# A change to a kernel

A Trainium2 kernel in raw Bass. Each change is traced through the code before it is run; then its result is given, and at the end why.

## The inputs

From the reference program:

~~~python
D_MODEL = 1024
BATCH = 1
SEQ = 256
DEPTH = 2
CTX_LEN = 256
GRID_W = 64
N_MIXERS = 2
N_LAYERS_A = (DEPTH + 1) // 2
N_LAYERS_B = DEPTH // 2
BRANCH_WIDTH = D_MODEL
DA_HEAD_DIM = 64
DA_HEADS = BRANCH_WIDTH // (2 * DA_HEAD_DIM)
DA_QK_WIDTH = DA_HEADS * 2 * DA_HEAD_DIM
DA_IN_WIDTH = 2 * DA_QK_WIDTH + 2 * BRANCH_WIDTH
GQ_HEAD_DIM = 128
GQ_HEADS = BRANCH_WIDTH // GQ_HEAD_DIM
GQ_KV_HEADS = 2
GQ_Q_WIDTH = GQ_HEADS * GQ_HEAD_DIM
GQ_KV_WIDTH = GQ_KV_HEADS * GQ_HEAD_DIM
GQ_IN_WIDTH = GQ_Q_WIDTH + 2 * GQ_KV_WIDTH + BRANCH_WIDTH
ROPE_THETA = 10000.0
Q_BLOCK = 128
NORM_EPS = 1e-6
DEPTH_2 = 1
CHUNK = 64
HEAD_DIM = 64
MIX_WIDTH = D_MODEL
A_WIDTH = MIX_WIDTH // 2
B_WIDTH = MIX_WIDTH - A_WIDTH
A_HEADS = A_WIDTH // HEAD_DIM
B_HEADS = B_WIDTH // HEAD_DIM
KV_LATENT = 128
IDX_HEADS = 4
IDX_DIM = 32
TOPK_MAX = 256
NUM_BUCKETS = 32
MAX_DISTANCE = 128
ROPE_BASE = 10000.0
RMS_EPS = 1e-6
GN_EPS = 1e-5
IN_WIDTH = sum(IN_SIZES)
_drawn_inputs = setup_inputs
def setup_inputs(seed=0):
    out = dict(first_inputs(seed))
    for name, value in second_inputs(seed + 1).items():
        if name != "x":
            out[name + "_2"] = value
    return out
def setup_inputs(seed=0):
    import zlib
    import numpy as np
    out = dict(_drawn_inputs(seed))
    spreads = {}
    factors = {'b_qk_g': 3.729,
     'q_norm_w_2': 8.0,
     'k_norm_w_2': 8.0,
     'kv_norm_w_2': 8.0,
     'rel_bias_2': 14.674,
     'ret_gn_w_2': 103.063,
     'ret_gn_b_2': 93.225,
     'norm2_w_2': 13.773}
    for name, (base, spread) in spreads.items():
        noise = np.random.default_rng([zlib.crc32(name.encode()), seed]).standard_normal(out[name].shape)
        drawn = base * np.exp(spread * noise) if base else spread * noise
        out[name] = __import__('jax').numpy.asarray(drawn.astype(out[name].dtype))
    for name, factor in factors.items():
        out[name] = (out[name] * factor).astype(out[name].dtype)
    return out
~~~

## The kernel

This version passes the check below. Parts that the changes do not touch are left out, as marked.

~~~python
import math
from contextlib import ExitStack
import concourse.bass as bass
from concourse import mybir
F32 = mybir.dt.float32
F32R = mybir.dt.float32r
ALU = mybir.AluOpType
ACTF = mybir.ActivationFunctionType
AX_X = mybir.AxisListType.X
P = 128
D = 1024
KT = D // P
XT = 2
NT = 4
COLS = 512
HALF_KT = 4
RING = 3
RAW = 6
HEADS = 8
# ... lines 20 to 30 left out
FIRST, SECOND = range(HALF_KT), range(HALF_KT, KT)
class Sequence:
    def __init__(self, moved):
        self.moved, self.count, self.last = moved, {}, None
    def note(self, ins, sem):
        self.count[sem.name] = self.count.get(sem.name, 0) + 1
        self.last = (sem, self.count[sem.name])
    def freed(self, ins, name):
        self.last = self.moved(name)
# ... lines 40 to 55 left out
    for stage, chunks in (("out0", 2), ("in1", 5), ("out1", 2), ("in2", 6), ("out2", 2)):
# ... lines 57 to 81 left out
def banks_plan():
    order = {b: [] for b in range(8)}
    place = {}
    def put(name, bank):
        place[name] = (bank, len(order[bank]))
        order[bank].append(name)
    turn = [0]
    def gemm_unit(stage, c, t):
        put((stage, c, t), turn[0] % 2)
        turn[0] += 1
    def units(stage, chunks):
# ... lines 93 to 95 left out
    def norm(stage, ks=range(KT)):
        for k in ks:
            put((stage, k), 2 + k % 4)
    def to_feature(stage, tiles):
        for t in tiles:
            for h in range(2):
                put((stage, t, h), 2 + (2 * t + h) % 4)
    put(("silu",), 7)
    put(("cols",), 7)
    for n, c in enumerate(ADA0_ORDER[0:2]):
        put(("ada0", c, 0), n)
# ... lines 107 to 113 stand in the diff
        put(("in0", 0, t), [0, 1, 6, 7][t])
    for c in range(6):
        for t in range(NT):
            if c:
# ... lines 118 to 126 left out
    for p in range(NT * HEADS):
        if p % HALF_KT == 0:
            gemm_unit("in0", *BESIDE_ATTENTION0[p][0:2])
        if p == 27:
            put(("turn_o0", 0, 0), 1)
            put(("turn_o0", 0, 1), 1)
# ... lines 133 to 139 left out
    to_feature("turn_o0", TILES0[1:])
    units("out0", range(1))
# ... lines 142 to 144 left out
    norm("norm1")
    units("in1", range(3))
# ... lines 147 to 152 left out
        put(("ada1", 4 + c, 0), 6 + c)
        put(("gate1", 0, c), 6 + c)
    for p in range(XT * HEADS):
        put(("s1", p), 2 + p % 2)
# ... lines 157 to 163 stand in the diff
    units("in2", range(6))
    for t in range(XT):
        put(("turn_c", t), 4 + t)
    for t in range(XT):
# ... lines 168 to 193 left out
    for n, bank in enumerate((0, 1, 0, 4)):
# ... lines 195 to 204 left out
def block_kernel(nc, a, out):
# ... lines 206 to 208 left out
    half_no = {key: g for g, key in enumerate(halves)}
    place = banks_plan()
    ctx = ExitStack()
    with ctx:
        def sb(name, shape, dt=F32):
            return ctx.enter_context(nc.sbuf_tensor(name, shape, dt))
        def sem(name):
            return ctx.enter_context(nc.semaphore(name))
# ... lines 217 to 225 left out
        qT = sb("qT", [P, HEADS, NT * P])
        kT = sb("kT", [P, HEADS, NT * P])
        vbuf = sb("vbuf", [P, NT, D])
        zbuf = sb("zbuf", [P, NT, D])
        gate0 = sb("gate0", [P, 2, D])
        sc = sb("sc", [P, 8, COLS])
# ... lines 232 to 291 left out
        psum = ctx.enter_context(nc.psum_tensor("psum", [P, 8, COLS], F32))
        toep_dram = nc.dram_tensor("toep_scratch", (HEADS, COLS), F32, kind="Internal").ap()
        landed = [sem(f"raw_landed{i}") for i in range(RAW)]
        ada0_landed = [sem(f"ada0_landed{i}") for i in range(8)]
        s_whi, s_wlo, s_wused = sem("w_hi_ready"), sem("w_lo_ready"), sem("w_first_half_used")
        s_adaused = sem("ada_first_half_used")
        full = [sem(f"bank{b}_full") for b in range(8)]
        free = [sem(f"bank{b}_free") for b in range(8)]
        s_v, s_a, s_g = sem("vector_seq"), sem("scalar_seq"), sem("pool_seq")
        s_cin, s_vec, s_sel = sem("c_in"), sem("vectors_in"), sem("selector_in")
        s_xin, s_ctxin, s_par, s_par1, s_par2 = sem("x_in"), sem("ctx_in"), sem("params_in"), sem("ada1_params_in"), sem("block2_in")
        s_cst = sem("cstat_ready")
        s_mod = sem("mod_rows_ready")
        s_silu = sem("silu_exp")
        s_silu_v = sem("silu_cols")
        s_xn, s_h, s_act = sem("xn_ready"), sem("act_hi_ready"), sem("act_ready")
        s_rot, s_attn = sem("rot_ready"), sem("attn_in_ready")
        s_mx, s_ex, s_comb, s_pt = sem("max_ready"), sem("exp_ready"), sem("probs_ready"), sem("probsT_ready")
        s_tanh, s_sq = sem("tanh_ready"), sem("square_sum_ready")
        s_powin, s_powout = sem("mean_ready"), sem("rstd_ready")
        s_tok = sem("gated_ready")
        s_rinv = sem("rinv_ready")
        s_lamin, s_lamout = sem("lambda_sums"), sem("lambda_exps")
        s_toep, s_toepw, s_toepr, s_idx = sem("toep_ready"), sem("toep_written"), sem("toep_read"), sem("idx_relu_ready")
        s_store = sem("stored")
        s_outr = sem("out_ready")
        s_yc = sem("centred")
        s_half = sem("minus_half")
        s_modx, s_psq = sem("x_modulated"), sem("product_square_sum_ready")
        s_mark, s_onehot = sem("taken_ready"), sem("onehot_in")
        s_xn1, s_modc = sem("xn1_ready"), sem("context_modulated")
        s_late, s_ka = sem("late_params_in"), sem("keys_normed")
        s_hsq = sem("head_square_sum_ready")
        s_res, s_yret = sem("residual_ready"), sem("retention_head_done")
        N_CIN, N_VEC, N_LATE = 3, 6, 10
        mrow0g = gate0[:, 0, :]
        def mod_rows(l, c):
            if l == 0:
# ... lines 330 to 333 left out
        ss_norm.update({("norm1", t): 4 + t for t in range(NT)})
# ... lines 335 to 337 left out
        ss_post.update({("out1", t): 20 + 2 * t for t in range(XT)})
# ... lines 339 to 377 left out
        for g, (stage, c, h) in enumerate(halves):
# ... lines 379 to 389 left out
        for n, (stage, c, h) in enumerate(loads):
# ... lines 391 to 393 left out
        for n, (stage, c, h) in enumerate(loads):
# ... lines 395 to 403 left out
        for stage, count in (("norm0", 8), ("turn_o0", 8), ("norm1", 8), ("norm1c", 8), ("turn_o1", 4), ("norm2", 8),
                             ("turn_o2", 4), ("norm3", 8), ("hidden", 2 * FFN_STEPS)):
# ... lines 406 to 431 left out
        def bank(name, n=COLS):
# ... lines 433 to 435 left out
        def _(sp):
# ... lines 437 to 448 left out
            def modulation(c):
                for h in range(2):
                    n = 2 * c + h
                    sp.dma_start(ada0_bufs[n], half_src("ada0", c, h)[0]).then_inc(ada0_landed[n], 16)
# ... lines 453 to 503 left out
        def tile_cols(t, n=1):
            return slice(t * P, (t + n) * P)
        def features1(stage, k):
            return sc[:, 4 + k % 4, 0:XT * P] if stage == "norm1" else v_flat[:, 2048 + XT * P * (k % 4):2048 + XT * P * (k % 4 + 1)]
        def query_rstd(p):
            t, h = divmod(p, HEADS)
            n0 = pow_at[("qk1", h // 4, t)][1] + h % 4
            return rstd[:, n0:n0 + 1]
# ... lines 512 to 518 stand in the diff
        NORM_COLS = {"norm2": C_N1, "norm3": C_N2}
        h_base, n = {}, 0
        for stage, count in (("norm0", 8), ("turn_o0", 8), ("norm1", 8), ("norm1c", 8), ("turn_o1", 4), ("norm2", 8),
                             ("turn_o2", 4), ("norm3", 8), ("hidden", 2 * FFN_STEPS)):
            h_base[stage] = n
            n += count
        act_base = {"norm0": 0, "norm1": 8, "norm1c": 16}
        act_of = {"in0": "norm0", "out0": "turn_o0", "in1": "norm1", "out1": "turn_o1", "in2": "norm2",
                  "out2": "turn_o2", "gu": "norm3"}
        tok_base = {"turn_o0": 0, "turn_o1": NT, "turn_o2": NT + XT}
        before_act = {"norm0": None, "turn_o0": "in0", "norm1": "out0", "turn_o1": "in1", "norm2": "out1",
                      "turn_o2": "in2", "norm3": "out2"}
# ... lines 531 to 537 left out
        z_first0, z_first1 = half_no[("in0", 6, 0)], half_no[("in1", 3, 0)]
# ... lines 539 to 546 left out
        def _(pe):
# ... lines 548 to 566 left out
            def gemm_unit(stage, c, t, ks=range(KT)):
                name = (stage, c, t)
                o = psum[:, place[name][0], :] if ks[0] else begin(name)
                g0 = half_no[(stage, c, 0)]
                n = half_width(halves[g0])
                for k in ks:
                    h, kk = divmod(k, HALF_KT)
                    if kk == 0:
                        pe.wait_ge(s_wlo, g0 + h + 1)
                    hi, lo = w_views(g0 + h)
                    act_ready(stage, c, t, k)
                    x_hi, x_lo = act_hi[:, k, tile_cols(t)], act_lo[:, k, tile_cols(t)]
                    pe.matmul(o[:, 0:n], x_hi, hi[:, kk, :], start=(k == 0), stop=False)
                    pe.matmul(o[:, 0:n], x_hi, lo[:, kk, :], start=False, stop=False)
                    mm = pe.matmul(o[:, 0:n], x_lo, hi[:, kk, :], start=False, stop=(k == KT - 1))
                    if k == HALF_KT - 1 and t == (gemm_tiles(stage, c)[-1] if stage != "gu" else XT - 1):
                        mm.then_inc(s_wused, 1)
                    elif k == KT - 1:
                        mm.then_inc(bank_full(name), 1)
# ... lines 586 to 619 left out
            def norm(stage, ks=range(KT)):
                tiles = norm_tiles[stage]
                if stage in ("norm1", "norm1c"):
                    pe.wait_ge(s_xn1, tiles[-1] + 1)
# ... lines 624 to 639 left out
            def to_feature(stage, tiles, src, parts=(0, 1)):
                for t in tiles:
                    pe.wait_ge(s_tok, tok_base[stage] + feature_no(stage, t) + 1)
                    for h in parts:
                        o = begin((stage, t, h))
                        for i in range(HALF_KT):
                            k = h * HALF_KT + i
                            mm = pe.transpose(o[:, tile_cols(i)], src[:, t, k * P:(k + 1) * P], ident[:])
                        mm.then_inc(bank_full((stage, t, h)), 1)
# ... lines 649 to 664 left out
            def ada0(c):
# ... lines 666 to 696 left out
            def scores0(p):
# ... lines 698 to 700 left out
                for s in range(2):
                    rows = slice(64 * s, 64 * s + 64)
                    o = begin(("s0", p, s))
                    pe.matmul(o[:, 0:n], qT[rows, h, tile_cols(t)], kT[rows, h, keys], start=True, stop=True).then_inc(bank_full(("s0", p, s)), 1)
            units = [(c, t) for c in range(6) for t in range(NT)]
# ... lines 706 to 730 left out
            for p in range(NT * HEADS):
# ... lines 732 to 735 left out
                c, t, ks = BESIDE_ATTENTION0[p]
# ... lines 737 to 746 left out
            to_feature("turn_o0", [1, 3], zbuf)
# ... lines 748 to 755 left out
            gemm_unit("out0", 1, 2, FIRST)
            gemm_unit("out0", 1, 3, FIRST)
            gemm_unit("out0", 1, 2, SECOND)
            norm("norm1", FIRST)
            gemm_unit("out0", 1, 3, SECOND)
            norm("norm1", SECOND)
            units = [(c, t) for c in range(3) for t in gemm_tiles("in1", c)]
            for n in range(len(units) + 2):
                if n < len(units):
# ... lines 765 to 770 stand in the diff
                if n < len(units) and units[n] in NORM_IN1:
# ... lines 772 to 777 stand in the diff
                t, h = divmod(p, HEADS)
                o = begin(("s1", p))
                pe.matmul(o, qT[:, h, tile_cols(t)], kT[:, h // 4, :], start=True, stop=True).then_inc(bank_full(("s1", p)), 1)
            def values1(p):
# ... lines 782 to 785 left out
                for i in range(NT):
                    mm = pe.matmul(o[:, 0:P], probs[:, tile_cols(i)], vbuf[:, i, tile_cols(h // 4)],
                                   start=(i == 0), stop=(i == NT - 1))
                mm.then_inc(bank_full(("pv1", p)), 1)
# ... lines 790 to 808 stand in the diff
            pe.matmul(o[0:HEADS, :], relb[:], onehot, start=True, stop=True).then_inc(bank_full(("bias",)), 1)
            norm("norm2")
            gemm_unit("in2", 0, 0)
            gemm_unit("in2", 0, 1)
# ... lines 813 to 981 left out
        def _(act):
            seq = Sequence(moved)
            done_halves = [0]
            def split_through(g):
                while done_halves[0] <= min(g, len(halves) - 1):
                    n = done_halves[0]
                    at, size = load_no[halves[n]], half_size(halves[n])
                    act.wait_ge(landed[at % RAW], landed_at[at])
                    if n >= RING:
                        act.wait_ge(*released[n - RING])
                    seq.note(act.activation(w_hi[:, n % RING, 0:size], raw[:, at % RAW, 0:size],
                                             ACTF.Copy).then_inc(s_whi, 1), s_whi)
                    done_halves[0] += 1
# ... lines 995 to 1003 left out
            def square_sum(name, src, dst_junk, accum=None):
                act.wait_ge(*seq.last)
                if accum is None:
                    ins = act.activation(dst_junk, src, ACTF.Square)
                else:
                    ins = act.activation(dst_junk, src, ACTF.Square, accum_out=accum)
                assert seq.count.get(s_sq.name, 0) == sq_no[name], name
                seq.note(ins.then_inc(s_sq, 1), s_sq)
# ... lines 1012 to 1034 left out
            def to_feature(stage, tiles, parts=(0, 1)):
                for t in tiles:
                    act.wait_ge(*finished(features_used(stage, t)))
                    for h in parts:
                        act.wait_ge(*finished((stage, t, h)))
                        ps = psum[:, place[(stage, t, h)][0], :].rearrange("p (k n) -> p k n", k=HALF_KT)
                        dst = act_hi[:, h * HALF_KT:(h + 1) * HALF_KT, tile_cols(t)]
                        if stage == "turn_o0":
                            ins = act.activation(dst, ps, ACTF.Identity, scale=cols[:, C_SUB:C_SUB + 1], bias=zero[:])
                        else:
                            ins = act.activation(dst, ps, ACTF.Copy)
                        seq.note(ins.then_inc(s_h, 1), s_h)
            def move(dst, name, n=COLS, scale=1.0, wait_for=None):
# ... lines 1048 to 1053 left out
                seq.freed(act.activation(dst, src, ACTF.Copy, scale=scale).then_inc(bank_free(name), 1), name)
            def tanh_half(dst, name, n=COLS):
                act.wait_ge(*finished(name))
                seq.note(act.activation(dst, psum[:, place[name][0], 0:n], ACTF.Tanh, scale=0.5).then_inc(s_tanh, 1), s_tanh)
# ... lines 1058 to 1064 left out
            seq.note(act.activation(silu_t[:, 1, :], silu_t[:, 0, :], ACTF.Tanh, scale=0.5).then_inc(s_silu, 1), s_silu)
# ... lines 1066 to 1127 left out
            def beside0(p):
                c, t, ks = BESIDE_ATTENTION0[p]
# ... lines 1130 to 1138 left out
            seq.note(act.activation(lam_s[:, 2:4], lam_s[:, 0:2], ACTF.Exp).then_inc(s_lamout, 1), s_lamout)
# ... lines 1140 to 1155 left out
            def out_unit(stage, c, t):
                name = (stage, c, t)
                act.wait_ge(*finished(name))
                ps = psum[:, place[name][0], :]
                if c == 0:
                    seq.note(act.activation(y_tok[:, t, 0:COLS], ps, ACTF.Copy).then_inc(s_a, 1), s_a)
# ... lines 1162 to 1172 left out
            def norm_square(stage, t, at):
                act.wait_ge(s_res, at + 1)
                square_sum((stage, t), xs[:, t, :], xn[:, t, :], ss[:, ss_norm[(stage, t)]:ss_norm[(stage, t)] + 1])
            run_chunk("out0", 0, unit_out0)
            def normed1(t):
                act.wait_ge(s_powout, pow_at[("norm1", t)][0] + 1)
                n0 = pow_at[("norm1", t)][1]
                act.activation(xn[:, t, :], xs[:, t, :], ACTF.Copy, scale=rstd[:, n0:n0 + 1]).then_inc(s_xn1, 1)
            def modulated1(stage, k):
# ... lines 1182 to 1186 left out
                ps = psum[:, place[name][0], XT * P * (s and k % 2):]
                ps = ps[:, 0:XT * P]
# ... lines 1189 to 1196 left out
                if s:
                    seq.note(ins.then_inc(s_modc, 1), s_modc)
# ... lines 1199 to 1204 left out
            norm_square("norm1", 1, 1)
            normed1(1)
            split_through(half_no[("in1", 0, 0)] + 1)
            out_unit("out0", 1, 2)
            for k in FIRST:
                modulated1("norm1", k)
            out_unit("out0", 1, 3)
            for k in SECOND:
                modulated1("norm1", k)
            split_through(half_no[("in1", 0, 0)] + 2)
            norm_square("norm1", 2, 2)
            units1 = [(c, t) for c in range(3) for t in gemm_tiles("in1", c)]
            unit_no = {u: n for n, u in enumerate(units1)}
            def move_turned1(name):
                _, c, t = name
                if c < 2:
                    move(qT[:, 4 * c:4 * c + 4, tile_cols(t)], name, scale=float(P) ** -0.5)
                else:
                    move(kT[:, 0:2, tile_cols(t)], name, n=256)
            def unit1(c, t):
# ... lines 1225 to 1246 stand in the diff
            for c in range(3):
                run_chunk("in1", c, unit1, ahead=4 if c else 3)
            for u in units1[-2:]:
                move_turned1(("turn1", *u))
            def exp1(p):
# ... lines 1252 to 1255 left out
                seq.freed(act.activation(sc[:, p % 2, :], psum[:, b, :], ACTF.Exp, scale=query_rstd(p), bias=nmax[:, p % 2, 0:1],
                                             accum_out=rsum[:, p % 2, 0:1]).then_inc(bank_free(("s1", p)), 1), ("s1", p))
            exp1(0)
            z_units1 = [(c, t) for c in (3, 4) for t in range(XT)]
            for p in range(XT * HEADS):
# ... lines 1261 to 1265 left out
                if p % 4 == 3:
                    c, t = z_units1[p // 4]
                    tanh_half(zbuf[:, t, (c - 3) * COLS:(c - 2) * COLS], ("in1", c, t))
                if p == 6:
# ... lines 1270 to 1277 stand in the diff
            split_through(half_no[("in2", 0, 0)] + 1)
            norm_square("norm2", 1, NT + 1)
            norm("norm2")
            split_through(half_no[("in2", 0, 0)] + 2)
            def split():
                split_through(done_halves[0])
            def small_parts(t):
                name = ("in2", 0, t)
                ps = psum[:, place[name][0], :]
                act.wait_ge(*finished(name))
                seq.note(act.activation(iq[:, t, :], ps[:, 128:256], ACTF.Copy).then_inc(s_a, 1), s_a)
                seq.note(act.activation(ik4[:, t, :].rearrange("p (r d) -> p r d", r=4),
                                         ps[:, 256:288].unsqueeze(1).broadcast_to((P, 4, 32)), ACTF.Copy).then_inc(s_a, 1), s_a)
                seq.note(act.activation(iw[:, t, :], ps[:, 288:292], ACTF.Copy, scale=0.5).then_inc(s_a, 1), s_a)
                square_sum(("lat", t), ps[:, 0:P], vecs[:], ss[:, ss_lat + t:ss_lat + t + 1])
            def queries(t):
                name = ("in2", 1, t)
                act.wait_ge(*finished(name))
                square_sum(("qa", t), psum[:, place[name][0], :], sc[:, 5 + t, :])
                move(qa_tok[:, t, :], name)
            def latent_parts(t):
# ... lines 1299 to 1301 left out
                seq.note(act.activation(cT[:, tile_cols(t)], tp[:, 0:P], ACTF.Copy,
                                         scale=cols[:, C_KV:C_KV + 1]).then_inc(s_a, 1), s_a)
                seq.note(act.activation(iqT[:, tile_cols(t)], tp[:, P:2 * P], ACTF.Copy).then_inc(s_a, 1), s_a)
                seq.freed(act.activation(ikT[:, tile_cols(t)], tp[:, 2 * P:3 * P], ACTF.Copy).then_inc(bank_free(nm), 1), nm)
# ... lines 1306 to 1342 left out
            def exp2(p):
                act.wait_ge(s_mx, (NT + XT) * HEADS + p + 1)
                for e in range(2):
                    v = sc[:, p % 2, 256 * e:256 * e + 256]
                    done = s_ex if e else s_a
                    seq.note(act.activation(v, v, ACTF.Exp, bias=nmax[:, p % 2, e:e + 1],
                                             accum_out=rsum[:, p % 2, e:e + 1]).then_inc(done, 1), done)
# ... lines 1350 to 1387 left out
            def gate_tanh(j, t):
# ... lines 1389 to 1391 left out
                seq.note(act.activation(sc[:, t, 0:256], psum[:, 4 + t, 0:256], ACTF.Tanh, scale=0.5).then_inc(s_tanh, 1), s_tanh)
            def hidden_hi(j):
                for t in range(XT):
                    act.wait_ge(*finished(("turn_h", j, t)))
                    if j >= 2:
                        act.wait_ge(*released[half_no[("down", j - 2, 0)]])
                    ps = psum[:, 6 + t, 0:256].rearrange("p (k n) -> p k n", k=2)
                    k = 2 * (j % 2)
                    seq.note(act.activation(act_hi[:, k:k + 2, tile_cols(XT + t)], ps, ACTF.Copy).then_inc(s_h, 1), s_h)
# ... lines 1401 to 1438 left out
        def _(dve):
            seq = Sequence(moved)
            done_halves = [0]
            def split_through(g):
                while done_halves[0] <= min(g, len(halves) - 1):
                    n = done_halves[0]
                    r = slice(0, half_size(halves[n]))
                    dve.wait_ge(s_whi, n + 1)
                    at = load_no[halves[n]] % RAW
                    seq.note(dve.tensor_tensor(w_lo[:, at, r], raw[:, at, r],
                                                w_hi[:, n % RING, r].bitcast(F32), ALU.subtract).then_inc(s_wlo, 1), s_wlo)
                    done_halves[0] += 1
# ... lines 1451 to 1498 left out
            def to_feature(stage, tiles, parts=(0, 1)):
                for t in tiles:
                    dve.wait_ge(*finished(features_used(stage, t)))
                    for h in parts:
                        name = (stage, t, h)
                        dve.wait_ge(s_h, h_base[stage] + 2 * feature_no(stage, t) + h + 1)
                        ps = psum[:, place[name][0], :].rearrange("p (k n) -> p k n", k=HALF_KT)
                        r = slice(h * HALF_KT, (h + 1) * HALF_KT)
                        lo, hi = act_lo[:, r, tile_cols(t)], act_hi[:, r, tile_cols(t)].bitcast(F32)
                        if stage == "turn_o0":
                            ins = dve.scalar_tensor_tensor(out=lo, in0=ps, scalar=cols[:, C_SUB:C_SUB + 1], in1=hi,
                                                           op0=ALU.mult, op1=ALU.subtract)
                        else:
                            ins = dve.tensor_tensor(lo, ps, hi, ALU.subtract)
                        seq.freed(ins.then_inc(bank_free(name), 1), name)
# ... lines 1514 to 1558 left out
            def mod_sums(l, c):
# ... lines 1560 to 1563 left out
                ps = psum[:, place[nm][0], 0:8].rearrange("p (k s) -> p k s", s=2)
# ... lines 1565 to 1588 left out
            def unit0(c, t):
                name = ("in0", c, t)
                if c < 4:
                    dve.wait_ge(*finished(name))
                    ps = psum[:, place[name][0], :]
# ... lines 1594 to 1596 left out
                    else:
                        seq.note(dve.tensor_copy(rot_buf(("turn0", c, t)), ps).then_inc(s_rot, 1), s_rot)
# ... lines 1599 to 1606 left out
            seq.note(dve.tensor_tensor(prod, pairs[:, :, 0, :], pairs[:, :, 1, :], ALU.mult).then_inc(s_v, 1), s_v)
# ... lines 1608 to 1612 left out
            seq.note(dve.tensor_scalar(neg_lambda, lam_s[:, 3:4], LAMBDA_INIT, lam_s[:, 2:3], ALU.subtract,
                                        ALU.subtract).then_inc(s_v, 1), s_v)
# ... lines 1615 to 1620 left out
            def comb0(p):
# ... lines 1622 to 1627 left out
                seq.note(dve.reciprocal(r[:, 0:2], rsum[:, p % 2, :]).then_inc(s_v, 1), s_v)
                dve.wait_ge(*seq.last)
                seq.note(dve.tensor_scalar(r[:, 2:3], r[:, 1:2], neg_lambda, rsum[:, p % 2, 0:1], ALU.mult, ALU.mult).then_inc(s_v, 1), s_v)
# ... lines 1631 to 1646 left out
            def gated(t):
# ... lines 1648 to 1650 left out
                for h in range(HEADS):
                    z = zbuf[:, t, tile_cols(h)]
                    done = s_tok if h == HEADS - 1 else s_v
                    seq.note(dve.scalar_tensor_tensor(out=z, in0=qT[:, h, tile_cols(t)], scalar=r[:, h:h + 1], in1=z,
                                                      op0=ALU.mult, op1=ALU.mult).then_inc(done, 1), done)
            def beside0(p):
                c, t, ks = BESIDE_ATTENTION0[p]
                if ks[-1] == KT - 1:
                    gate_z(zbuf[:, t, (c - 6) * COLS:(c - 5) * COLS], ("in0", c, t))
            seq.note(dve.tensor_tensor(qkn2[:, 1, :], qkn2[:, 1, :], qkn2[:, 0, :], ALU.mult).then_inc(s_v, 1), s_v)
# ... lines 1661 to 1683 left out
            def gates1(c):
# ... lines 1685 to 1690 left out
                seq.note(dve.tensor_tensor(gate1[:, r], gate1[:, r], k_flat[:, 2 * D + c * COLS:2 * D + (c + 1) * COLS], ALU.mult)
                         .then_inc(s_v, 1), s_v)
            def gates0(c):
# ... lines 1694 to 1700 left out
                for s in range(2):
                    dve.wait_ge(*seq.last)
                    seq.note(dve.tensor_tensor(gate0[:, s, r], sc[:, 2 * c + s, :], gate0[:, 1, r], ALU.mult).then_inc(s_v, 1), s_v)
            def post_mean(l, t):
# ... lines 1705 to 1707 left out
                seq.note(dve.tensor_tensor(y_tok[:, t, 0:COLS], y_tok[:, t, 0:COLS], gate[:, 0:COLS], ALU.mult).then_inc(s_v, 1), s_v)
# ... lines 1709 to 1711 left out
                seq.note(dve.tensor_tensor(ss[:, n0:n0 + 1], ss[:, n0:n0 + 1], ss[:, n0 + 1:n0 + 2], ALU.add).then_inc(s_v, 1), s_v)
# ... lines 1713 to 1720 left out
            def norm_mean(stage, t):
                squares((stage, t))
                n0 = ss_norm[(stage, t)]
                mean_power((stage, t), ss[:, n0:n0 + 1], 1, 1.0 / D)
# ... lines 1725 to 1736 left out
            def lo1(stage, k):
# ... lines 1738 to 1743 left out
                if s:
                    dve.wait_ge(s_modc, k + 1)
# ... lines 1746 to 1754 left out
            for t in range(XT):
                post_mean(0, t)
                residual(0, t)
                norm_mean("norm1", t)
            split_through(half_no[("in1", 0, 0)] + 1)
            for k in range(KT):
                lo1("norm1", k)
            post_mean(0, 2)
            residual(0, 2)
            split_through(half_no[("in1", 0, 0)] + 2)
            norm_mean("norm1", 2)
            rope_q = sc[:, 7, :].rearrange("p (w t s d) -> p w t s d", w=2, t=XT, s=2)
            for w in range(2):
                for s in range(2):
                    g = qk_g[:, 0, 64 * (s ^ w):64 * (s ^ w) + 64]
                    seq.note(dve.tensor_tensor(rope_q[:, w, :, s, :], rope_b[:, w], g.unsqueeze(1).broadcast_to((P, XT, 64)),
                                               ALU.mult).then_inc(s_v, 1), s_v)
            units1 = [(c, t) for c in range(3) for t in gemm_tiles("in1", c)]
            unit_no = {u: n for n, u in enumerate(units1)}
            def unit1(c, t):
# ... lines 1775 to 1780 stand in the diff
                seq.note(dve.tensor_reduce(ss[:, n0:n0 + w], sc[:, 5 + n % 2, 0:w * P].rearrange("p (h d) -> p h d", d=P),
                                            AX_X, ALU.add).then_inc(s_v, 1), s_v)
                dve.wait_ge(*seq.last)
                mean_power(key, ss[:, n0:n0 + w], w, 1.0 / P)
                nm = ("turn1", c, t)
                rot_free(nm)
                if c < 2:
                    rope(psum[:, place[name][0], :], (rope_q[:, 0, t], rope_q[:, 1, t]), w, 64, rot_buf(nm), name)
# ... lines 1789 to 1796 stand in the diff
                r, buf = rs(key), sc[:, 5 + n % 2, w * P:2 * w * P] if t < XT else rot_buf(nm)
                for h in range(w):
                    ins = dve.scalar_tensor_tensor(out=buf[:, tile_cols(h)], in0=psum[:, place[name][0], tile_cols(h)],
                                                   scalar=r[:, h:h + 1], in1=qk_g[:, 1, :],
                                                   op0=ALU.mult, op1=ALU.mult)
                    if h == w - 1:
                        seq.freed(ins.then_inc(bank_free(name), 1), name)
                    else:
                        seq.note(ins.then_inc(s_v, 1), s_v)
# ... lines 1806 to 1815 left out
            def max1(p):
# ... lines 1817 to 1821 left out
                seq.note(dve.tensor_reduce(m, psum[:, b, :], AX_X, ALU.max, negate=True).then_inc(s_v, 1), s_v)
                dve.wait_ge(*seq.last)
                seq.note(dve.tensor_scalar(m, m, query_rstd(p), None, ALU.mult).then_inc(s_mx, 1), s_mx)
            def out1(p):
                t, h = divmod(p, HEADS)
# ... lines 1827 to 1832 stand in the diff
            for p in range(XT * HEADS):
                if p + 1 < XT * HEADS:
                    max1(p + 1)
                dve.wait_ge(*moved(("s1", p)))
                dve.wait_ge(*seq.last)
                seq.note(dve.reciprocal(rinv[:, p % 2, 0:1], rsum[:, p % 2, 0:1]).then_inc(s_rinv, 1), s_rinv)
                if p:
                    out1(p - 1)
                if p % 4 == 3:
                    c, t = z_units1[p // 4]
                    gate_z(zbuf[:, t, (c - 3) * COLS:(c - 2) * COLS], ("in1", c, t))
                if p == 7:
# ... lines 1845 to 1858 stand in the diff
            residual_steps(1, range(XT), XT + 1)
            split_through(half_no[("in2", 0, 0)] + 1)
            dve.wait_ge(*finished(("bias",)))
            seq.note(dve.tensor_copy(toep, psum[0:HEADS, place[("bias",)][0], :]).then_inc(s_toep, 1), s_toep)
            free_bank(("bias",))
            norm_lo("norm2")
            split_through(half_no[("in2", 0, 0)] + 2)
            def split():
                split_through(done_halves[0])
# ... lines 1868 to 1873 left out
            def query_means(t):
                squares(("qa", t))
                n0 = 120 + 8 * t
                seq.note(dve.tensor_reduce(ss[:, n0:n0 + 8], sc[:, 5 + t, :].rearrange("p (h d) -> p h d", d=64),
                                            AX_X, ALU.add).then_inc(s_v, 1), s_v)
# ... lines 1879 to 1885 left out
            def keys2(t):
# ... lines 1887 to 1891 left out
                seq.note(dve.tensor_copy(va[:, t, :], lp[:, 64:128]).then_inc(s_v, 1), s_v)
                r = rs(("ka", t))
                seq.note(dve.scalar_tensor_tensor(out=ka2[:, t, 0:64], in0=lp[:, 0:64], scalar=r, in1=qkn2[:, 1, :],
                                                   op0=ALU.mult, op1=ALU.mult).then_inc(s_v, 1), s_v)
# ... lines 1896 to 1898 left out
            def index_scores(t):
                acc = score[:, t, :]
                for i in range(4):
                    dve.wait_ge(*moved(("idx", t, i)))
                    r = relus[:, t, i, :]
                    if i:
                        dve.wait_ge(*seq.last)
                        seq.note(dve.scalar_tensor_tensor(out=acc, in0=r, scalar=iw[:, t, i:i + 1], in1=acc,
                                                           op0=ALU.mult, op1=ALU.add).then_inc(s_v, 1), s_v)
                    else:
                        seq.note(dve.tensor_scalar(acc, r, iw[:, t, 0:1], None, ALU.mult).then_inc(s_v, 1), s_v)
                dve.wait_ge(*seq.last)
                for half in range(2):
                    limit = t * P + 64 * (half + 1)
                    if limit < 256:
                        seq.note(dve.memset(score[64 * half:64 * half + 64, t, limit:256], INADMISSIBLE).then_inc(s_v, 1), s_v)
            def top(t, first, last):
                acc = score[:, t, :]
                for _ in range(first, last):
                    dve.wait_ge(*seq.last)
                    seq.note(dve.max(best, acc).then_inc(s_v, 1), s_v)
                    dve.wait_ge(*seq.last)
                    seq.note(dve.match_replace(acc, best, acc, LOWEST).then_inc(s_v, 1), s_v)
# ... lines 1922 to 1925 left out
            def decayed(h):
# ... lines 1927 to 1930 left out
                ps = psum[:, place[nm][0], :]
                m = sc[:, 4 + h % 2, :]
                seq.note(dve.tensor_tensor(m[:, 0:256], ps[:, 0:256], decay[:, h, :], ALU.mult).then_inc(s_v, 1), s_v)
                seq.freed(dve.tensor_tensor(m[:, 256:384], ps[:, 256:384], decay[:, h, 0:P], ALU.mult).then_inc(bank_free(nm), 1), nm)
            def centred(t):
# ... lines 1936 to 1940 left out
                seq.note(dve.tensor_reduce(ss[:, n0:n0 + 8], y, AX_X, ALU.add).then_inc(s_v, 1), s_v)
                dve.wait_ge(*seq.last)
                seq.note(dve.tensor_scalar(ss[:, n0:n0 + 8], ss[:, n0:n0 + 8], 1.0 / 64, None, ALU.mult).then_inc(s_v, 1), s_v)
# ... lines 1944 to 1961 left out
            def out2(p):
                t, hp = divmod(p, 4)
                dve.wait_ge(s_ex, p + 1)
                seq.note(dve.reciprocal(rinv[:, p % 2, 0:2], rsum[:, p % 2, :]).then_inc(s_v, 1), s_v)
                dve.wait_ge(*seq.last)
                dve.wait_ge(*finished(("pv2", p)))
                ps = psum[:, place[("pv2", p)][0], 0:P].rearrange("p (e d) -> p e d", e=2)
# ... lines 1969 to 1971 left out
            def group_mean(t):
                squares(("gn", t))
                n0 = 140 + 16 * t + 8
                seq.note(dve.tensor_reduce(ss[:, n0:n0 + 8], sc[:, 6 + t, :].rearrange("p (h d) -> p h d", d=64), AX_X, ALU.add).then_inc(s_v, 1), s_v)
                dve.wait_ge(*seq.last)
                mean_power(("gn", t), ss[:, n0:n0 + 8], 8, 1.0 / 64, GN_EPS)
            def group_norm(t, first, last):
                yc = sc[:, 4 + t, :].rearrange("p (h d) -> p h d", d=64)
                flat = sc[:, 4 + t, :]
                for i in range(first, last):
                    dve.wait_ge(*seq.last)
                    if i == 0:
                        seq.note(dve.tensor_tensor(yc, yc, rs(("gn", t)).unsqueeze(2).broadcast_to((P, 8, 64)), ALU.mult).then_inc(s_v, 1), s_v)
                    elif i == 1:
                        seq.note(dve.tensor_tensor(flat, flat, gn_wb[:, 0, :], ALU.mult).then_inc(s_v, 1), s_v)
                    elif i == 2:
                        seq.note(dve.tensor_tensor(flat, flat, gn_wb[:, 1, :], ALU.add).then_inc(s_v, 1), s_v)
                    else:
                        seq.note(dve.scalar_tensor_tensor(out=mix[:, t, 512:1024], in0=flat, scalar=0.5, in1=gb[:, t, :],
                                                          op0=ALU.mult, op1=ALU.mult).then_inc(s_tok, 1), s_tok)
# ... lines 1992 to 2092 left out
            def hidden_lo(j):
                for t in range(XT):
                    dve.wait_ge(s_h, h_base["hidden"] + 2 * j + t + 1)
                    ps = psum[:, 6 + t, 0:256].rearrange("p (k n) -> p k n", k=2)
# ... lines 2097 to 2149 left out
def kernel(**inputs):
# ... lines 2151 to 2159 left out
    for key, v in arrays.items():
        args[key[3:]] = nc.dram_tensor(key, v.shape, mybir.dt.from_np(v.dtype), kind="ExternalInput").ap()
# ... lines 2162 to 2165 left out
~~~

## The check

Each version is built for the chip and then run in the instruction-level simulator with its race detector on. The run must end, and the outputs must be finite and agree with the reference within bounds. A version can fail by a data race, a semaphore race, a deadlock, NaN or inf, wrong values, a read of memory that it has not written, or a refusal by the build. The simulator fills memory that was never written with NaN and refuses most reads of bytes that still belong to an earlier tile.

## Change 1, to the kernel above

~~~diff
--- before.py
+++ after.py
@@ -107,7 +107,7 @@
         put(("mod0", c), 6 + n)
     norm("norm0", range(HALF_KT))
     for n, c in enumerate(ADA0_ORDER[2:4]):
-        put(("ada0", c, 0), 4 + n)
+        put(("ada0", c, 0), 6 - n)
         put(("mod0", c), 4 + n)
     norm("norm0", range(HALF_KT, KT))
     for t in range(NT):
@@ -157,7 +157,9 @@
         put(("t1", p), 6)
         put(("pv1", p), 7)
     units("in1", range(3, 5))
-    to_feature("turn_o1", range(XT))
+    for t in range(XT):
+        for h in range(2):
+            put(("turn_o1", t, h), 4 - 2 * t + h)
     units("out1", range(2))
     put(("bias",), 6)
     norm("norm2")
@@ -512,7 +514,7 @@
         def feature_no(stage, t):
             return FEATURE_TILES[stage].index(t)
         def features_used(stage, t):
-            return ("in0", 7, t) if stage == "turn_o0" else ("in2", 5, t) if stage == "turn_o2" else last_unit(before_act[stage])
+            return {"turn_o0": ("in0", 7, t), "turn_o1": ("in1", 4, t), "turn_o2": ("in2", 5, t)}[stage]
         def last_unit(stage):
             c = GEMM_CHUNKS[stage] - 1
             return (stage, c, gemm_tiles(stage, c)[-1])
@@ -765,6 +767,8 @@
                     gemm_unit("in1", *units[n])
                 if n >= 2:
                     turn(("turn1", *units[n - 2]), 4 if units[n - 2][0] < 2 else 2)
+                if n == len(units):
+                    gemm_unit("in1", 3, 0, ks=range(0, 5))
                 if n < len(units) and units[n] in BESIDE_IN1:
                     for h in range(2):
                         ada_half("ada1", BESIDE_IN1[units[n]], h)
@@ -772,6 +776,7 @@
                     norm("norm1c", NORM_IN1[units[n]])
                 if n < len(units) and units[n] in GATE_IN1:
                     gate_row(1, 0, GATE_IN1[units[n]])
+            gemm_unit("in1", 3, 0, ks=range(5, 7))
             for c, t in units:
                 pe.wait_ge(*moved(("turn1", c, t)))
             def scores1(p):
@@ -790,19 +795,22 @@
             z_units1 = [(c, t) for c in (3, 4) for t in range(XT)]
             scores1(0)
             scores1(1)
-            gemm_unit("in1", *z_units1[0], ks=FIRST)
+            gemm_unit("in1", 3, 0, ks=range(7, 8))
             for p in range(XT * HEADS):
                 pe.wait_ge(*moved(("s1", p)))
                 turn_probs(("t1", p), sc[:, p % 2, :], NT)
-                if p and p % 2 == 0:
+                if p >= 4 and p % 2 == 0:
                     gemm_unit("in1", *z_units1[p // 4], ks=(FIRST, SECOND)[(p // 2) % 2])
                 if p + 2 < XT * HEADS:
                     scores1(p + 2)
                 values1(p)
-            to_feature("turn_o1", range(XT), zbuf)
-            for c in range(2):
-                for t in range(XT):
-                    gemm_unit("out1", c, t)
+                if p == 13:
+                    to_feature("turn_o1", [0], zbuf)
+            gemm_unit("out1", 0, 0)
+            to_feature("turn_o1", [1], zbuf)
+            gemm_unit("out1", 0, 1)
+            gemm_unit("out1", 1, 0)
+            gemm_unit("out1", 1, 1)
             pe.wait_ge(s_late, 16 * N_LATE)
             pe.wait_ge(s_onehot, 16)
             o = begin(("bias",))
@@ -1225,22 +1233,23 @@
                 n = unit_no[(c, t)]
                 if n >= 2:
                     move_turned1(("turn1", *units1[n - 2]))
+                if (c, t) == (1, 1):
+                    norm_square("norm1", 3, 3)
                 name = ("in1", c, t)
                 act.wait_ge(*finished(name))
                 ps = psum[:, place[name][0], :]
                 if n >= 2:
                     act.wait_ge(s_powin, pow_at[("qk1", *units1[n - 2])][0] + 1)
+                w = 4 if c < 2 else 2
+                square_sum(("qk1", c, t), ps[:, 0:w * P], sc[:, 5 + n % 2, 0:w * P])
                 if c == 2:
                     seq.note(act.activation(vbuf[:, t, 0:256], ps[:, 256:512], ACTF.Copy).then_inc(s_a, 1), s_a)
-                w = 4 if c < 2 else 2
-                square_sum(("qk1", c, t), ps[:, 0:w * P], sc[:, 5 + n % 2, 0:w * P])
                 if n and units1[n - 1] in BESIDE_IN1:
                     part = BESIDE_IN1[units1[n - 1]]
                     move(mod_rows(1, part), ("ada1", part, 0))
                 if (c, t) == (0, 0):
                     normed1(2)
-                elif (c, t) == (1, 0):
-                    norm_square("norm1", 3, 3)
+                elif (c, t) == (1, 1):
                     normed1(3)
                 for k in NORM_IN1.get((c, t), ()):
                     modulated1("norm1c", k)
@@ -1270,8 +1279,11 @@
                     split_through(z_first1 + 3)
                 if p == 8:
                     split_through(z_first1 + 4)
-            split_through(half_no[("out1", 0, 0)] + 1)
-            to_feature("turn_o1", range(XT))
+                if p == 13:
+                    split_through(half_no[("out1", 0, 0)] + 1)
+                if p == 14:
+                    to_feature("turn_o1", [0])
+            to_feature("turn_o1", [1])
             for c in range(2):
                 run_chunk("out1", c, lambda c, t: out_unit("out1", c, t), before_norm=(c == 1))
             norm_square("norm2", 0, NT)
@@ -1775,6 +1787,8 @@
                 n, w = unit_no[(c, t)], 4 if c < 2 else 2
                 name = ("in1", c, t)
                 key = ("qk1", c, t)
+                if (c, t) == (1, 1):
+                    norm_mean("norm1", 3)
                 squares(key)
                 n0 = 80 + 4 * n
                 dve.wait_ge(*seq.last)
@@ -1789,8 +1803,6 @@
                     if (c, t) == (0, 1):
                         post_mean(0, 3)
                         residual(0, 3)
-                    elif (c, t) == (1, 0):
-                        norm_mean("norm1", 3)
                     elif (c, t) == (1, 1):
                         gates1(0)
                     return
@@ -1827,6 +1839,11 @@
                 dve.wait_ge(*finished(("pv1", p)))
                 seq.freed(dve.tensor_scalar(qT[:, h, tile_cols(t)], psum[:, 7, 0:P], rinv[:, p % 2, 0:1], None,
                                                 ALU.mult).then_inc(bank_free(("pv1", p)), 1), ("pv1", p))
+            def gated1(t, h0, h1, done):
+                dve.wait_ge(*seq.last)
+                z = zbuf[:, t, h0 * P:h1 * P].rearrange("p (h d) -> p h d", d=P)
+                seq.note(dve.scalar_tensor_tensor(out=z, in0=qT[:, h0:h1, tile_cols(t)], scalar=0.5, in1=z,
+                                                   op0=ALU.mult, op1=ALU.mult).then_inc(done, 1), done)
             z_units1 = [(c, t) for c in (3, 4) for t in range(XT)]
             dve.wait_ge(*seq.last)
             max1(0)
@@ -1845,14 +1862,16 @@
                     split_through(z_first1 + 3)
                 if p == 9:
                     split_through(z_first1 + 4)
+                if p == 11:
+                    gated1(0, 0, HEADS, s_tok)
+                if p == 13:
+                    gated1(1, 0, HEADS // 2, s_v)
+                if p == 14:
+                    split_through(half_no[("out1", 0, 0)] + 1)
+                    to_feature("turn_o1", [0])
             out1(XT * HEADS - 1)
-            dve.wait_ge(*seq.last)
-            for t in range(XT):
-                z = zbuf[:, t, :].rearrange("p (h d) -> p h d", d=P)
-                seq.note(dve.scalar_tensor_tensor(out=z, in0=qT[:, :, tile_cols(t)], scalar=0.5, in1=z,
-                                                   op0=ALU.mult, op1=ALU.mult).then_inc(s_tok, 1), s_tok)
-            split_through(half_no[("out1", 0, 0)] + 1)
-            to_feature("turn_o1", range(XT))
+            gated1(1, HEADS // 2, HEADS, s_tok)
+            to_feature("turn_o1", [1])
             run_chunk("out1", 0, lambda c, t: None)
             run_chunk("out1", 1, lambda c, t: residual_steps(1, range(XT), t), before_norm=True)
             residual_steps(1, range(XT), XT)
~~~

### Trace

1. Hunks in order.
 - Plan: the third `ada0` row goes to bank 6 and the fourth to 5 (were 4, 5).
 - Plan: `turn_o1` takes banks 4, 5 for t=0 and 2, 3 for t=1.
 - `features_used("turn_o1", t)` becomes `("in1", 4, t)`.
 - PE: `("in1",3,0)` is split into ks 0-4 at n==8, 5-6 after that loop, 7 before the head loop; from p=4 the loop does the other units.
 - PE: `turn_o1` tile 0 at p==13, tile 1 between two `out1` units.
 - ACT `unit1`: `norm_square("norm1",3,3)` and `normed1(3)` move to (1,1); the `qk1` square now precedes the `vbuf` copy.
 - ACT: the out1 split goes to p==13, tile 0 features to p==14.
 - DVE: `norm_mean("norm1",3)` moves to the head of (1,1); `gated1` replaces the tail gating; the split and tile 0 features move to p==14.

2. Bank plan, `ada0`. Bank 6 holds `mod0` of the first pair, then the third `ada0` row, then `("in0",0,2)`, put there by `[0, 1, 6, 7][t]`. Bank 5 keeps norm0 k=3, the fourth row, its `mod0`. Each later claimant is put after the earlier one. The PE body of `ada0` is left out; the printed order shows no conflict.

3. `turn_o1` at p==13. Does tile 0 hit a score bank? `put(("s1", p), 2 + p % 2)` uses 2 and 3, t1 is 6, pv1 is 7, the gemms 0 and 1. Tile 0 takes 4 and 5, so it misses scores 14 and 15. Tile 1 takes 2 and 3 after the loop, and norm2 follows on 2 to 5. Closed.

4. Gating. `gated1(0,0,8)` at p=11 needs heads p 0..7: `out1(p - 1)` wrote p=7 at trip 8. It needs zbuf tile 0 gated for (3,0) at p=3 and (4,0) at p=11, and it stands after that `gate_z`. `gated1(1,0,4)` at p=13 needs p 8..11, written by trip 12, and (3,1) gated at p=7. The last half follows `out1(15)` and `gate_z` of (4,1) at p=15. Each call opens with `dve.wait_ge(*seq.last)`. s_tok rises once per tile, to NT+1 and NT+2, which `tok_base` expects.

5. Activation overwrite. `act_hi` tile 0 is overwritten at p=14; its last reader is `("in1",4,0)`, whose SECOND runs at p=10. `("in1",4,1)` at p=12 and 14 reads tile 1, covered by the wait on `("in1",4,1)`. Closed.

6. Weight ring, counting halves from in1. Out1's second half is 11 and needs half 8 released, by (4,1) k=3 at PE p=12. ACT asks at p=13, DVE at p=14, and PE needs it after the loop. No cycle. For the early (3,0), k=4 needs half 7, whose slot needs half 4, released by (2,3) at k=3 on PE n=7, before n==8. The body of `run_chunk` is left out, but no printed wait puts n==8 before its own weights.

7. Square order. The `assert seq.count.get(...) == sq_no[name]` check: norm1 3 used to follow qk1 (1,0); it now precedes qk1 (1,1). Nothing lies between, so the number is kept. The same holds for the power order on DVE. `normed1(3)` moved past unit (1,0): were `NORM_IN1` to contain (1,0), ACT would wait on a PE norm that waits on `s_xn1`. That table is left out, so this stays a question only.

8. The reorder in ACT `unit1`. Old order for c == 2: copy `vbuf[:, t, 0:256] <- ps[:, 256:512]`, then `square_sum`, which opens with `act.wait_ge(*seq.last)` and so waited for the copy. s_sq therefore meant that both ACT reads of the bank were over. New order: the square increments s_sq, and only then is the copy issued, incrementing s_a. Who frees the bank?

9. DVE `unit1` for c == 2: `squares(key)`, a reduce of `sc`, `mean_power`, `rot_free(nm)`, `rs(key)`, then `in0=psum[:, place[name][0], tile_cols(h)]` for two heads, the last with `bank_free(name)`. For c == 2 that increment is the bank's release. The named dependencies are squares, power and rotation buffer; the bodies of `squares`, `rot_free` and `rs` are left out, but none is changed and none had cause to name the copy's s_a count. The chain starts from the square, now before the copy.

10. Does anything else order that copy before the next write of the bank? Run n=6, (2,2), with the in1 units alternating two banks. The next unit there is (3,0), n=8. Formerly (3,0) began after the loop `pe.wait_ge(*moved(("turn1", c, t)))`; ACT makes the moves of units 6 and 7 after all its copies, so that loop ordered everything. Now (3,0) starts at n==8, ahead of that loop. Before it PE has `turn` of unit 6, which needs DVE's rotation buffer, and `begin`, which needs DVE's free. ACT's move of turn 5 is issued at unit 7, after the copy of unit 6, but no printed wait makes (3,0) need it. The first k needs half 6, whose slot only needs half 3, released by (1,1); so the weights give no necessary order either.

11. So PE's `start` matmul of (3,0), writing all 512 columns, has no printed path from ACT's read of columns 256:512 of (2,2). DVE's read of columns 0:256 of that bank is likewise unordered with ACT's copy, for all four c == 2 tiles. By the Trainium skill's page on PSUM, two engines in one bank and quadrant collide even at disjoint columns, reads against reads included. The Pool power step usually makes DVE late, but that is timing, not order.

12. Does `vbuf` itself reach its reader safely? `values1` comes after the moved-turn loop, later on ACT than the copies. That closes.

13. Weighing: the gating, ring and bank plan hold. The copy placed behind the square removes the only printed order between ACT's read of a key/value bank and both DVE's read and the bank's release, and the early (3,0) removes the later cover. An unordered access in PSUM is the likely first failure; a hang through `NORM_IN1` is only possible. What could save it is an unseen wait in a helper.

Verdict before the run: it fails with a data race (chance of passing: 30 in 100).

### Result

The version failed with a data race.

~~~text
PsumBankConflict: PSUM bank conflict (core 0): DVE READ(psum) and the earlier Activation READ(psum) both use PSUM bank 0, partitions 0-31, and nothing orders them: the earlier instruction is Activation instruction #310 and engine DVE is only synchronized with Activation instructions through #309.
Prior Instruction I-5592 : ACT Activation out=[dt.float32@vbuf_set:[[4096, 128], [1, 256]]] in=[dt.float32@psum_set+256:[[4096, 128], [1, 256]], 0, 1, 0] func=ActivationFunctionType.Copy  update:S[scalar_seq]++1
Current Instruction I-7262 : DVE TensorScalarPtr wait:S[rstd_ready]>=21 out=[dt.float32@sc_set+2816:[[4096, 128], [1, 128]]] in=[dt.float32@psum_set:[[4096, 128], [1, 128]], dt.float32@rstd_set+60:[[128, 128], [1, 1]], dt.float32@qk_g_set+128:[[256, 128], [1, 128]]] op0=AluOpType.mult reverse0=False op1=AluOpType.mult reverse1=False apply_transpose=False is_tensor_scalar_addr=False is_scalar_tensor_tensor=True is_tensor_tensor_scan=False negate_second_output=False  update:S[vector_seq]++1
~~~

## Why change 1 failed

Another version passed the same check. Against the failing version:

~~~diff
--- before.py
+++ after.py
@@ -321,7 +321,7 @@
         s_half = sem("minus_half")
         s_modx, s_psq = sem("x_modulated"), sem("product_square_sum_ready")
         s_mark, s_onehot = sem("taken_ready"), sem("onehot_in")
-        s_xn1, s_modc = sem("xn1_ready"), sem("context_modulated")
+        s_xn1, s_modc, s_vals = sem("xn1_ready"), sem("context_modulated"), sem("values1_copied")
         s_late, s_ka = sem("late_params_in"), sem("keys_normed")
         s_hsq = sem("head_square_sum_ready")
         s_res, s_yret = sem("residual_ready"), sem("retention_head_done")
@@ -1243,7 +1243,7 @@
                 w = 4 if c < 2 else 2
                 square_sum(("qk1", c, t), ps[:, 0:w * P], sc[:, 5 + n % 2, 0:w * P])
                 if c == 2:
-                    seq.note(act.activation(vbuf[:, t, 0:256], ps[:, 256:512], ACTF.Copy).then_inc(s_a, 1), s_a)
+                    seq.note(act.activation(vbuf[:, t, 0:256], ps[:, 256:512], ACTF.Copy).then_inc(s_vals, 1), s_vals)
                 if n and units1[n - 1] in BESIDE_IN1:
                     part = BESIDE_IN1[units1[n - 1]]
                     move(mod_rows(1, part), ("ada1", part, 0))
@@ -1807,6 +1807,7 @@
                         gates1(0)
                     return
                 r, buf = rs(key), sc[:, 5 + n % 2, w * P:2 * w * P] if t < XT else rot_buf(nm)
+                dve.wait_ge(s_vals, t + 1)
                 for h in range(w):
                     ins = dve.scalar_tensor_tensor(out=buf[:, tile_cols(h)], in0=psum[:, place[name][0], tile_cols(h)],
                                                    scalar=r[:, h:h + 1], in1=qk_g[:, 1, :],
~~~

The change swaps two ACT instructions in `unit1`. Before, the copy `vbuf[:, t, 0:256]` from `ps[:, 256:512]` came first. `square_sum` then opened with `act.wait_ge(*seq.last)`, so its `s_sq` increment meant that the copy was over too. Now the square comes first and the copy raises only `s_a` afterwards.

DVE takes its order from the square: `squares(key)`, then mean, power and `rs(key)`. Its `scalar_tensor_tensor` reads the same bank. The message fits unit (2,0). `vbuf_set` has no offset, so t=0. With n=4, `sc_set+2816` is 5·512+256. DVE knows ACT through #309, most likely the square, and the copy is #310. DVE reads columns 0:128 and ACT reads 256:512 of bank 0. The deciding rule is in the message and in the Trainium skill's PSUM page: one bank and quadrant, two engines, reads included, columns irrelevant.

The repair gives the copy its own `s_vals` increment and adds `dve.wait_ge(s_vals, t + 1)` before the DVE reads. Only these copies raise it, in tile order, so t+1 is exact. It also precedes the DVE instruction that frees the bank. This is a cure.

A chip could be harmed: the PSUM page measures a ScalarE read against a VectorE read as `PSUM_COLLISION` with wrong data when they overlap. Whether they overlap here was not run.

The trace in hindsight. The forecast was right. Steps 8 and 9 decided it: the copy moved behind the square, whose semaphore starts the DVE chain. Step 11 named the reported pair, ACT's copy read against DVE's read.



Step 9 rested on the left-out bodies of `squares`, `rot_free` and `rs`; the message settles that none orders the copy. Step 2 leaned on the left-out `ada0` body, and step 6 on that of `run_chunk`. Step 11's "usually makes DVE late" is a guess.

The second hazard, `("in1", 3, 0)` overwriting the bank before the copy, is not named by the message. In the passing version the bank's release follows the `s_vals` wait. Step 7's `NORM_IN1` hang is closed by the pass, since that version keeps the same move.

To carry over. When two reads of one PSUM bank are swapped on an engine, check which of them the consumer's semaphore now covers, and whether the other is still ordered before another engine's read of that bank, even at disjoint columns.
